# A change to a kernel

A Trainium2 kernel in Tile for eight cores. Each change is traced through the code before it is run; then its result is given, and at the end why.

## The inputs

From the reference program:

~~~python
D_MODEL = 2048
BATCH = 1
SEQ = 256
DEPTH = 1
MIX_WIDTH = D_MODEL
POOL_WINDOWS = (2, 4, 8, 16)
N_POOL_GROUPS = len(POOL_WINDOWS)
POOL_WIDTH = MIX_WIDTH // 2
POOL_GROUP_DIM = POOL_WIDTH // N_POOL_GROUPS
FOURIER_WIDTH = MIX_WIDTH - POOL_WIDTH
N_FOURIER_HEADS = 4
FOURIER_HEAD_DIM = FOURIER_WIDTH // N_FOURIER_HEADS
N_EXPERT_GROUPS = 4
EXPERTS_PER_GROUP = 4
N_EXPERTS = N_EXPERT_GROUPS * EXPERTS_PER_GROUP
TOP_K_IN_GROUP = 2
EXPERT_FF = D_MODEL // 4
RMS_EPS = 1e-6
kernel_name = "hybrid_pool_fourier_hmoe_block"
_drawn_inputs = setup_float32
def setup_float32(seed: int = 0) -> dict:
    key = jax.random.key(0)
    ks = jax.random.split(key, 20)
    f32 = jnp.float32
    nrm = lambda k, shp, fan: jax.random.normal(k, shp, f32) * (fan ** -0.5)
    return {
        "x": jax.random.normal(ks[0], (BATCH, SEQ, D_MODEL), f32),
        "g_mix": 1.0 + 0.02 * jax.random.normal(ks[1], (D_MODEL,), f32),
        "w_in": nrm(ks[2], (D_MODEL, MIX_WIDTH), D_MODEL),
        "w_pool": nrm(ks[3], (N_POOL_GROUPS, POOL_GROUP_DIM, POOL_GROUP_DIM), POOL_GROUP_DIM),
        "pool_scale": 1.0 + 0.02 * jax.random.normal(ks[4], (POOL_WIDTH,), f32),
        "w_fourier": nrm(ks[5], (N_FOURIER_HEADS, FOURIER_HEAD_DIM, FOURIER_HEAD_DIM), FOURIER_HEAD_DIM),
        "w_out": nrm(ks[6], (MIX_WIDTH, D_MODEL), MIX_WIDTH),
        "g_ffn": 1.0 + 0.02 * jax.random.normal(ks[7], (D_MODEL,), f32),
        "w_group_router": nrm(ks[8], (D_MODEL, N_EXPERT_GROUPS), D_MODEL),
        "b_group_router": 0.01 * jax.random.normal(ks[9], (N_EXPERT_GROUPS,), f32),
        "w_expert_router": nrm(ks[10], (D_MODEL, N_EXPERTS), D_MODEL),
        "b_expert_router": 0.01 * jax.random.normal(ks[11], (N_EXPERTS,), f32),
        "w_gate": nrm(ks[12], (N_EXPERTS, D_MODEL, EXPERT_FF), D_MODEL),
        "w_up": nrm(ks[13], (N_EXPERTS, D_MODEL, EXPERT_FF), D_MODEL),
        "w_down": nrm(ks[14], (N_EXPERTS, EXPERT_FF, D_MODEL), EXPERT_FF),
        "g_final": 1.0 + 0.02 * jax.random.normal(ks[15], (D_MODEL,), f32),
    }
def setup_float32(seed=0):
    import zlib
    import numpy as np
    out = dict(_drawn_inputs(seed))
    spreads = {}
    factors = {'g_mix': 3.026,
     'pool_scale': 3.107,
     'g_ffn': 4.738,
     'b_group_router': 8.0,
     'b_expert_router': 15.216,
     'g_final': 7.556}
    for name, (base, spread) in spreads.items():
        noise = np.random.default_rng([zlib.crc32(name.encode()), seed]).standard_normal(out[name].shape)
        drawn = base * np.exp(spread * noise) if base else spread * noise
        out[name] = __import__('jax').numpy.asarray(drawn.astype(out[name].dtype))
    for name, factor in factors.items():
        out[name] = (out[name] * factor).astype(out[name].dtype)
    return out
def setup_inputs():
    return {k: jnp.asarray(v).astype(jnp.bfloat16) for k, v in setup_float32(0).items()}
~~~

## The kernel

This version passes the check below. Parts that the changes do not touch are left out, as marked.

~~~python
import numpy as np
import concourse.bass as bass
from concourse import mybir
from concourse.replica_groups import get_cc_xor_peer_info
F32 = mybir.dt.float32
F16 = mybir.dt.float16
BF = mybir.dt.bfloat16
ALU = mybir.AluOpType
AF = mybir.ActivationFunctionType
AX = mybir.AxisListType
CORES = ("core_a", "core_b", "hbm")
GROUPS = [list(range(8))]
EPS = 1e-6
GCAP = 128
ECAP = 64
NEG = -3.0e38
def input_shard_spec():
    return {
        "w_in": (None, CORES),
        "w_out": (None, CORES),
        "w_pool": (("core_b", "hbm"), None, None),
        "w_fourier": (("core_b", "hbm"), None, None),
# ... lines 23 to 28 left out
    }
def _mix_constants():
    n = 256
    t = np.arange(n)
# ... lines 33 to 35 left out
    token = np.zeros((8, 128, 2, 512), np.float16)
# ... lines 37 to 49 left out
        token[core] = both.reshape(2, 128, 512).transpose(1, 0, 2).astype(np.float16)
    return token
def _core_scalars():
    pack = np.zeros((8, 128, 16), np.float32)
    for core in range(8):
        pack[core, :, 0] = 1.0 if core < 4 else 0.0
        pack[core, :, 1] = 0.0 if core < 4 else 1.0
        pack[core, :, 2] = 256.0 * (core // 2)
        pack[core, :, 4 + core // 2] = 1.0
        for e in range(2):
            pack[core, :, 8 + e] = 2 * (core % 2) + e + 1
    return pack
def kernel(tc, ins, outs):
    nc = tc.nc
    token_c = nc.inline_tensor(_mix_constants().reshape(8 * 128, 1024), name="token_mix")
    core_c = nc.inline_tensor(_core_scalars().reshape(8 * 128, 16), name="core_scalars")
    info = mybir.DependencyInfo(mybir.DependencyClass.Sync, mybir.DependencyReason.DATA)
    with tc.sbuf_pool(name="sb", bufs=1) as sb, tc.psum_pool(name="ps", bufs=2) as ps, tc.manual_schedule():
        _body(tc, nc, ins, outs, token_c, core_c, info, sb, ps)
def _body(tc, nc, ins, outs, token_c, core_c, info, sb, ps):
    V, A, T, P = nc.vector, nc.scalar, nc.tensor, nc.gpsimd
    def bank(tag, dtype=F32):
        return ps.tile([128, 512 if dtype == F32 else 1024], dtype, name="bank" + tag + str(mybir.dt.size(dtype)), tag=tag)
    x_sb = sb.tile([128, 2, 2048], BF, name="x_sb", tag="x_sb")
    w_in = sb.tile([128, 16, 256], BF, name="w_in_sb")
    w_out = sb.tile([128, 16, 256], BF, name="w_out_sb")
    xT = sb.tile([128, 16, 256], BF, name="xT")
    mix_all = sb.tile([128, 8, 2, 256], F16, name="mix_all")
    st_all = sb.tile([128, 8, 50], F32, name="st_all")
    xs_all = sb.tile([128, 8, 256], F16, name="xs_all")
    xr = sb.tile([32, 8, 256], BF, name="xr")
    nudge_all = sb.tile([128, 8, 1], F32, name="nudge_all")
    part_in = [w_in[64 * (d % 2):64 * (d % 2) + 64, 8 * (d // 2):8 * (d // 2) + 8] for d in range(4)]
    fin_all = w_out[:].rearrange("p (r a) b -> p r (a b)", a=2)
    over_in = [xT[64 * (d % 2):64 * (d % 2) + 64, 8 * (d // 2):8 * (d // 2) + 8] for d in range(4)]
    with tc.collective(
        replica_groups=GROUPS, sems=15,
        shared_outs=[mix_all[:], st_all[:], xs_all[:], xr[:], nudge_all[:], w_in[:], w_out[:], xT[:]],
    ) as cc:
        zeros = sb.tile([128, 512], BF, name="zeros")
        V.memset(zeros[:], 0.0)
        epst = sb.tile([128, 1], F32, name="epst")
        V.memset(epst[:], EPS)
        ident = sb.tile([128, 128], BF, name="ident")
        ident16 = sb.tile([128, 128], F16, name="ident16")
        ident32 = sb.tile([128, 128], F32, name="ident32")
        P.memset(ident32[:], 0.0)
        P.affine_select(out=ident32[:], in_=ident32[:], compare_op=ALU.not_equal, fill=1.0, base=0,
                        pattern=[[-1, 128]], channel_multiplier=1)
        V.tensor_copy(ident[:], ident32[:])
        V.tensor_copy(ident16[:], ident32[:])
        def warm(count):
            for _ in range(count):
                T.matmul(bank("G")[:], lhsT=zeros[:, 0:128], rhs=zeros[:], start=True, stop=True)
        warm(7)
        xv = ins["x"][0].rearrange("(p j) d -> p j d", j=2)
        wv = ins["w_in"].rearrange("(k p) c -> p k c", p=128)
        ov = ins["w_out"].rearrange("(k p) c -> p k c", p=128)
        for h in range(2):
            nc.sync.dma_start(out=x_sb[:, h], in_=xv[:, h])
        for h in range(4):
            nc.sync.dma_start(out=w_in[:, 4 * h:4 * h + 4], in_=wv[:, 4 * h:4 * h + 4])
        vecs = sb.tile([18, 128], BF, name="vecs")
        A.dma_start(out=vecs[0:16, :], in_=ins["g_mix"].rearrange("(k p) -> k p", p=128))
        A.dma_start(out=vecs[16:18, :], in_=ins["pool_scale"].rearrange("(k p) -> k p", p=128))
        std = sb.tile([128, 2], F32, name="std")
        A.activation(std[:, 0:1], epst[:], AF.Sqrt)
        pid = nc.sync.partition_id()
        token = sb.tile([128, 2, 512], F16, name="token_sb")
        nc.sync.dma_start(out=token[:].rearrange("p a b -> p (a b)"), in_=token_c[bass.ds(pid * 128, 128), :])
        wf = sb.tile([128, 2, 256], BF, name="wf")
        nc.sync.dma_start(out=wf[:], in_=ins["w_fourier"][0].rearrange("(p k) c -> p k c", k=2))
        wp = sb.tile([128, 2, 256], BF, name="wp")
        nc.sync.dma_start(out=wp[:], in_=ins["w_pool"][0].rearrange("(p k) c -> p k c", k=2))
        core = sb.tile([128, 16], F32, name="core_sb")
        nc.sync.dma_start(out=core[:], in_=core_c[bass.ds(pid * 128, 128), :])
        gB = sb.tile([128, 256], BF, name="gB")
        nc.sync.dma_start(out=gB[:], in_=ins["g_ffn"][bass.ds(pid * 256, 256)].rearrange("(o c) -> o c", o=1).to_broadcast([128, 256]))
        stream = []
        for h in range(4):
            stream.append(nc.sync.dma_start(out=w_out[:, 4 * h:4 * h + 4], in_=ov[:, 4 * h:4 * h + 4]))
        wr = sb.tile([128, 2, 20], BF, name="wr")
        P.dma_start(out=wr[:, :, 0:4], in_=ins["w_group_router"].rearrange("(k p) c -> p k c", p=128))
        P.dma_start(out=wr[:, :, 4:20], in_=ins["w_expert_router"].rearrange("(k p) c -> p k c", p=128))
        bias = sb.tile([128, 20], BF, name="bias")
        P.dma_start(out=bias[:, 0:4], in_=ins["b_group_router"].rearrange("(o c) -> o c", o=1).to_broadcast([128, 4]))
        P.dma_start(out=bias[:, 4:20], in_=ins["b_expert_router"].rearrange("(o c) -> o c", o=1).to_broadcast([128, 16]))
        gf4 = sb.tile([4, 512], BF, name="gf4")
        gv = ins["g_final"].rearrange("(q h d c) -> d q h c", q=2, h=2, d=2)
        for d in range(2):
            P.dma_start(out=gf4[2 * d:2 * d + 2].rearrange("q (h c) -> q h c", h=2), in_=gv[d])
        wg = [sb.tile([128, 16, 512], BF, name=f"wg{e}") for e in range(2)]
        wu = [sb.tile([128, 16, 512], BF, name=f"wu{e}") for e in range(2)]
        wd = [[sb.tile([128, 8, 256], BF, name=f"wd{e}{d}") for d in range(4)] for e in range(2)]
        for e in range(2):
            for dst, src in ((wg[e], ins["w_gate"]), (wu[e], ins["w_up"])):
                v = src[e].rearrange("(k p) f -> p k f", p=128)
                for h in range(8):
                    stream.append(nc.sync.dma_start(out=dst[:, 2 * h:2 * h + 2], in_=v[:, 2 * h:2 * h + 2]))
        vd = [ins["w_down"][e].rearrange("(p k) (q d c) -> p (k q) d c", k=4, q=2, d=4) for e in range(2)]
        for d in range(4):
            for k in range(2):
                for e in range(2):
                    cuts = (4, 6, 8) if (d, k, e) == (3, 1, 1) else (4 * k, 4 * k + 4)
                    for lo, hi in zip(cuts, cuts[1:]):
                        stream.append(nc.sync.dma_start(out=wd[e][d][:, lo:hi], in_=vd[e][:, lo:hi, d, :]))
        for i in range(5, len(stream)):
            tc.add_manual_dep(stream[i].ins, stream[i - 4].ins.name, info, reason="pace the weight stream")
        before = sb.tile([128, 128], BF, name="before")
        P.memset(before[:], 1.0)
        P.affine_select(out=before[:], in_=before[:], compare_op=ALU.is_gt, fill=0.0, base=0,
                        pattern=[[1, 128]], channel_multiplier=-1)
        ones = sb.tile([128, 128], BF, name="ones")
        P.memset(ones[:], 1.0)
        index4 = sb.tile([128, 4], F32, name="index4")
        P.iota(index4[:], pattern=[[1, 4]], base=0, channel_multiplier=0, allow_small_or_imprecise_dtypes=True)
        slots = sb.tile([128, 4, GCAP], F16, name="slots")
        P.iota(slots[:], pattern=[[256, 4], [1, GCAP]], base=0, channel_multiplier=0, allow_small_or_imprecise_dtypes=True)
        goff = sb.tile([128, 2, 4], BF, name="goff")
        P.iota(goff[:], pattern=[[0, 2], [256, 4]], base=0, channel_multiplier=0, allow_small_or_imprecise_dtypes=True)
        wr24 = sb.tile([128, 2, 24], F32, name="wr24")
        P.memset(wr24[:], 0.0)
        bias24 = sb.tile([128, 24], F32, name="bias24")
        P.memset(bias24[:], NEG)
        slot1 = sb.tile([128, ECAP], F16, name="slot1")
        P.iota(slot1[:], pattern=[[1, ECAP]], base=1, channel_multiplier=0, allow_small_or_imprecise_dtypes=True)
        pairs = sb.tile([128, 64], F32, name="pairs")
        P.memset(pairs[:], 1.0)
        P.affine_select(out=pairs[:], in_=pairs[:], compare_op=ALU.is_ge, fill=0.0, base=0,
                        pattern=[[-2, 64]], channel_multiplier=1)
        P.affine_select(out=pairs[:], in_=pairs[:], compare_op=ALU.is_ge, fill=0.0, base=1,
                        pattern=[[2, 64]], channel_multiplier=-1)
        quads = sb.tile([128, 2, 32, 2], F32, name="quads")
        P.tensor_tensor(quads[:].rearrange("p d t q -> p d (t q)")[:, 0].rearrange("p (t q) -> p t q", q=2),
                        pairs[:, 0:32].unsqueeze(2).to_broadcast([128, 32, 2]), pairs[:, 32:64].unsqueeze(2).to_broadcast([128, 32, 2]), ALU.add)
        P.tensor_copy(quads[:, 1], quads[:, 0])
        sel4 = sb.tile([4, 2, 32, 2], BF, name="sel4")
        P.memset(sel4[:], 0.0)
        P.affine_select(out=sel4[:], in_=sel4[:], compare_op=ALU.not_equal, fill=1.0, base=0,
                        pattern=[[-2, 2], [0, 32], [-1, 2]], channel_multiplier=1)
        selr = sb.tile([32, 4, 2, 32, 2], BF, name="selr")
        P.memset(selr[:], 1.0)
        P.affine_select(out=selr[:].rearrange("t i d s q -> t (i d) s q"), in_=selr[:].rearrange("t i d s q -> t (i d) s q"),
                        compare_op=ALU.is_equal, fill=0.0, base=0, pattern=[[0, 8], [-1, 32], [0, 2]], channel_multiplier=1)
# ... lines 194 to 196 left out
        epad = sb.tile([128, 2, 8], F32, name="epad")
        P.memset(epad[:], NEG)
        scratch = sb.tile([128, 2048], BF, name="scratch")
        ss = sb.tile([128, 2], F32, name="ss")
        wing = sb.tile([128, 16, 256], F16, name="wing", tag="wing")
        vt = sb.tile([128, 18], F32, name="vt")
        def transposes(j, h):
            pt = bank("A", BF)
            for k in range(8):
                T.transpose(pt[:, 128 * k:128 * k + 128], x_sb[:, j, 128 * (8 * h + k):128 * (8 * h + k) + 128], ident[:])
            return pt[:].rearrange("p (k t) -> p k t", k=8), xT[:, 8 * h:8 * h + 8, 128 * j:128 * j + 128]
        def scale_w_in(lo, hi):
            for k in range(lo, hi):
                V.tensor_scalar(wing[:, k], w_in[:, k], vt[:, k:k + 1], None, ALU.mult)
        for j in range(2):
            A.activation(scratch[:], x_sb[:, j], AF.Square, accum_out=ss[:, j:j + 1])
        A.activation(std[:], ss[:], AF.Sqrt, bias=epst[:], scale=1.0 / 2048)
        for h in range(2):
            src, dst = transposes(0, h)
            V.tensor_copy(dst, src)
        vp = bank("B", BF)
        T.transpose(vp[:, 0:18], vecs[:], ident[0:18, 0:18])
        V.tensor_copy(vt[:], vp[:, 0:18])
        for h in range(2):
            src, dst = transposes(1, h)
            V.tensor_copy(dst, src)
        scale_w_in(0, 12)
        for k in range(12, 16):
            A.activation(wing[:, k], w_in[:, k], AF.Copy, scale=vt[:, k:k + 1])
        rstd = sb.tile([128, 2], F32, name="rstd")
        V.reciprocal(rstd[:], std[:])
        wfm = sb.tile([128, 2, 256], BF, name="wfm")
        V.tensor_scalar(wfm[:], wf[:], core[:, 1:2], None, ALU.mult)
        out_scale = sb.tile([128, 2], F32, name="out_scale")
        V.tensor_scalar(out_scale[:], vt[:, 16:18], core[:, 0:1], core[:, 1:2], ALU.mult, ALU.add)
        u16 = sb.tile([128, 2, 256], F16, name="u16")
        pu = [bank("B") for _ in range(2)]
        for k in range(16):
            for j in range(2):
                T.matmul(pu[j][:, 0:256], lhsT=xT[:, k, 128 * j:128 * j + 128], rhs=wing[:, k], start=(k == 0), stop=(k == 15))
        V.tensor_scalar(u16[:, 0], pu[0][:, 0:256], rstd[:, 0:1], None, ALU.mult)
        A.activation(u16[:, 1], pu[1][:, 0:256], AF.Copy, scale=rstd[:, 1:2])
        w12 = sb.tile([128, 2, 2, 256], F16, name="w12")
        for which in range(2):
# ... lines 241 to 251 left out
        ab = sb.tile([128, 2, 512], F16, name="ab", tag="ab")
# ... lines 253 to 260 left out
        mixed = sb.tile([128, 2, 256], F16, name="mixed")
# ... lines 262 to 269 left out
        for i in range(2):
            inc = cc.remote_dma_broadcast_einops(mix_all[:, :, i], mixed[:, i], remote_sem=cc.sems[i], repeat="R p t -> S p R t")
            cc.wait_inc(cc.sems[i], inc, acquire=[mix_all[:, :, i]])
        warm(8)
        pid_pe = T.partition_id()
        px = [bank("C") for _ in range(2)]
        x2g = sb.tile([128, 2, 256], F32, name="x2g", tag="x2g")
        x2b = sb.tile([128, 2, 256], BF, name="x2b")
        stats = sb.tile([128, 50], F32, name="stats")
# ... lines 279 to 282 left out
        x2T = sb.tile([128, 4, 128], F32, name="x2T", tag="x2T")
# ... lines 284 to 293 left out
        for j in range(2):
# ... lines 295 to 298 left out
            if j == 0:
                A.copy(dst, pT[:, 0:256])
                for i in range(2):
                    A.activation(scratch[:, 0:256], px[i][:, 0:256], AF.Square, accum_out=stats[:, 48 + i:49 + i])
            else:
                V.tensor_copy(dst, pT[:, 0:256])
        for j in range(2):
            for i in range(2):
                T.matmul(pr[:, 24 * j:24 * j + 24], lhsT=x2T[:, 2 * j + i], rhs=wr24[:, i], start=(i == 0), stop=(i == 1))
        V.tensor_copy(stats[:, 0:48], pr[:, 0:48])
        inc = cc.remote_dma_broadcast_einops(st_all[:], stats[:], remote_sem=cc.sems[2], repeat="R p c -> S p R c")
        cc.wait_inc(cc.sems[2], inc, acquire=[st_all[:]])
        for j in range(2):
            A.copy(x2b[:, j], px[j][:, 0:256])
        inc = cc.remote_dma_broadcast_einops(xr[:], x2b[:], remote_sem=cc.sems[3], rearrange="R (S a) j c -> S (a j) R c")
        cc.wait_inc(cc.sems[3], inc, acquire=[xr[:]])
        warm(16)
        st = sb.tile([128, 50], F32, name="st")
        stv = st_all[:].rearrange("p r c -> p c r")
        V.tensor_reduce(st[:, 48:50], stv[:, 48:50], AX.X, ALU.add)
        std2 = sb.tile([128, 2], F32, name="std2")
        A.activation(std2[:], st[:, 48:50], AF.Sqrt, bias=epst[:], scale=1.0 / 2048)
        V.tensor_reduce(st[:, 0:48], stv[:, 0:48], AX.X, ALU.add)
        rstd2 = sb.tile([128, 2], F32, name="rstd2")
        V.reciprocal(rstd2[:], std2[:])
        h2 = sb.tile([128, 2, 256], F16, name="h2")
        for j in range(2):
            A.activation(h2[:, j], x2g[:, j], AF.Copy, scale=rstd2[:, j:j + 1])
        lg = sb.tile([128, 2, 24], F32, name="lg")
        for j in range(2):
            V.scalar_tensor_tensor(lg[:, j], st[:, 24 * j:24 * j + 24], rstd2[:, j:j + 1], bias24[:], ALU.mult, ALU.add)
        def ranked(values, name):
            top = sb.tile([128, 2, 8], F32, name=name + "_top")
            at = sb.tile([128, 2, 8], mybir.dt.uint32, name=name + "_at")
            for j in range(2):
                V.max(top[:, j], values[:, j])
            for j in range(2):
                V.max_index(at[:, j], top[:, j], values[:, j])
            return top, at
        gtop, gat = ranked(lg[:, :, 0:8], "g")
        ghot = sb.tile([128, 2, 4], BF, name="ghot")
        V.tensor_tensor(ghot[:], index4[:].unsqueeze(1).to_broadcast([128, 2, 4]), gat[:, :, 0:1].to_broadcast([128, 2, 4]), ALU.is_equal)
        sel = sb.tile([128, 2, 4, 4], F32, name="sel")
# ... lines 342 to 348 left out
        sidg = sb.tile([128, 2, 4], F32, name="sidg")
        V.tensor_tensor(sidg[:], pp[:, 0:8].rearrange("p (a b) -> p a b", a=2), ghot[:], ALU.mult)
        sid = sb.tile([128, 2], F32, name="sid")
        V.tensor_reduce(sid[:], sidg[:], AX.X, ALU.add)
        gath = sb.tile([128, 2, 512], F16, name="gath", tag="gath")
        for j in range(2):
            V.tensor_scalar(gath[:, j], slots[:].rearrange("p g s -> p (g s)"), sid[:, j:j + 1], None, ALU.is_equal)
        xs = sb.tile([128, 4, 2, 256], F16, name="xs", tag="xs")
# ... lines 357 to 370 left out
        inc = cc.remote_dma_broadcast_einops(xs_all[:], xs[:].rearrange("p g h c -> p (g h) c"), remote_sem=cc.sems[4],
                                             rearrange="R p S c -> S p R c")
        cc.wait_inc(cc.sems[4], inc, acquire=[xs_all[:]])
        etop, eat = ranked(epad, "e")
        warm(2)
        px3 = [bank("C") for _ in range(2)]
# ... lines 377 to 381 left out
        cg = sb.tile([128, 2, 4], F32, name="cg")
        V.tensor_tensor(cg[:], ghot[:], core[:, 4:8].unsqueeze(1).to_broadcast([128, 2, 4]), ALU.mult)
        ing = sb.tile([128, 2], F32, name="ing")
        V.tensor_reduce(ing[:], cg[:], AX.X, ALU.add)
        which1 = sb.tile([128, 2, 2], F32, name="which1")
        V.tensor_tensor(which1[:], core[:, 8:10].unsqueeze(1).to_broadcast([128, 2, 2]), ing[:].unsqueeze(2).to_broadcast([128, 2, 2]), ALU.mult)
        V.tensor_scalar(which1[:], which1[:], 1.0, None, ALU.subtract)
        hit = sb.tile([128, 2, 2, 2], F32, name="hit")
        V.tensor_tensor(hit[:], eat[:, :, 0:2].unsqueeze(2).to_broadcast([128, 2, 2, 2]),
                        which1[:].unsqueeze(3).to_broadcast([128, 2, 2, 2]), ALU.is_equal)
        mem = sb.tile([128, 2, 2], BF, name="mem")
# ... lines 393 to 396 left out
        mine = sb.tile([128, 2], F32, name="mine")
        V.tensor_scalar(mine[:], sid[:], core[:, 2:3], None, ALU.subtract)
        owng = sb.tile([128, 2, GCAP], F16, name="owng")
        for j in range(2):
            V.tensor_scalar(owng[:, j], slots[:, 0], mine[:, j:j + 1], None, ALU.is_equal)
        pos1 = sb.tile([128, 2, 2], F32, name="pos1")
        V.scalar_tensor_tensor(pos1[:], pe[:, 0:4].rearrange("p (a b) -> p a b", a=2), 1.0, mem[:], ALU.add, ALU.mult)
        own = sb.tile([128, 2, 2, ECAP], F16, name="own")
# ... lines 405 to 411 left out
        g2 = sb.tile([128, 128], F16, name="g2")
        V.tensor_copy(g2[:], pg2[:, 0:128])
        xg = sb.tile([128, 16, 128], F16, name="xg", tag="xg")
# ... lines 415 to 424 left out
        gexp = sb.tile([128, 2, 4], F32, name="gexp")
        V.tensor_tensor(gexp[:], lg[:, :, 0:4], gtop[:, :, 0:1].to_broadcast([128, 2, 4]), ALU.subtract)
        A.activation(gexp[:], gexp[:], AF.Exp)
        ew = sb.tile([128, 2, 2], F32, name="ew")
        V.tensor_tensor(ew[:], etop[:, :, 0:2], etop[:, :, 0:1].to_broadcast([128, 2, 2]), ALU.subtract)
        A.activation(ew[:], ew[:], AF.Exp)
        tiny = sb.tile([128, 1], F32, name="tiny")
        A.activation(tiny[:], epst[:], AF.Silu)
        gsum = sb.tile([128, 2], F32, name="gsum")
        V.tensor_reduce(gsum[:], gexp[:], AX.X, ALU.add)
        esum = sb.tile([128, 2], F32, name="esum")
        V.tensor_reduce(esum[:], ew[:], AX.X, ALU.add)
        den = sb.tile([128, 2], F32, name="den")
        V.tensor_tensor(den[:], esum[:], gsum[:], ALU.mult)
        rden = sb.tile([128, 2], F32, name="rden")
        V.reciprocal(rden[:], den[:])
        V.tensor_tensor(ew[:], ew[:], rden[:].unsqueeze(2).to_broadcast([128, 2, 2]), ALU.mult)
        hw = sb.tile([128, 2, 2, 2], F32, name="hw")
        V.tensor_tensor(hw[:], hit[:], ew[:].unsqueeze(2).to_broadcast([128, 2, 2, 2]), ALU.mult)
        comb = sb.tile([128, 2, 2], F32, name="comb")
        V.tensor_reduce(comb[:], hw[:], AX.X, ALU.add)
        wown = sb.tile([128, 2, 2, ECAP], BF, name="wown")
# ... lines 447 to 449 left out
        hots = sb.tile([128, 2, 4, 2], F32, name="hots")
        V.tensor_tensor(hots[:], index4[:].unsqueeze(1).unsqueeze(3).to_broadcast([128, 2, 4, 2]),
                        eat[:, :, 0:2].unsqueeze(2).to_broadcast([128, 2, 4, 2]), ALU.is_equal)
        hc = sb.tile([128, 2, 4], F32, name="hc")
        V.tensor_reduce(hc[:], hots[:], AX.X, ALU.add)
        full = sb.tile([128, 2, 4, 4], BF, name="full")
        V.tensor_tensor(full[:], ghot[:].unsqueeze(3).to_broadcast([128, 2, 4, 4]), hc[:].unsqueeze(2).to_broadcast([128, 2, 4, 4]), ALU.mult)
        act = sb.tile([128, 4, 2, ECAP], BF, name="act")
        sil = sb.tile([128, 2, 4, ECAP], F32, name="sil")
        cb = sb.tile([128, 2, ECAP], F32, name="cb")
        cnt = sb.tile([128, 1], F32, name="cnt")
        cnti = sb.tile([128, 1], mybir.dt.int32, name="cnti")
        scaT = sb.tile([128, 2, 128], F16, name="scaT")
        gfin = sb.tile([128, 512], F32, name="gfin", tag="x2T")
        def gate_up(e, w, tag):
            acc = bank(tag)
            for k in range(16):
                for f in range(4):
                    T.matmul(acc[:, ECAP * f:ECAP * f + ECAP], lhsT=w[:, k].rearrange("p (a f) -> p f a", f=4)[:, f],
                             rhs=xg[:, k, ECAP * e:ECAP * e + ECAP], start=(k == 0 and f == 0), stop=(k == 15), skip_group_check=True)
            return acc
        def activate(e, up):
            V.tensor_tensor(sil[:, e], sil[:, e], cb[:, e].unsqueeze(1).to_broadcast([128, 4, ECAP]), ALU.mult)
            V.tensor_tensor(act[:, :, e], sil[:, e], up[:, 0:256].rearrange("p (a b) -> p a b", a=4), ALU.mult)
        part = sb.tile([128, 4, 2, 2, 256], BF, name="part", tag="wing")
        ga = gate_up(0, wg[0], "B")
# ... lines 476 to 480 left out
            T.matmul(cbp[:, 0:128], lhsT=ones[:], rhs=wown[:, j].rearrange("p a b -> p (a b)"), start=(j == 0), stop=(j == 1))
        V.tensor_copy(cb[:].rearrange("p a b -> p (a b)"), cbp[:, 0:128])
        A.activation(sil[:, 1].rearrange("p a b -> p (a b)"), ga[:, 0:256], AF.Silu)
        A.activation(tiny[:], epst[:], AF.Sqrt)
        activate(0, up0)
        pst = bank("A", F16)
        for j in range(2):
            T.transpose(pst[:, 128 * j:128 * j + 128], own[:, j].rearrange("p a b -> p (a b)"), ident16[:])
        A.copy(scaT[:].rearrange("p a b -> p (a b)"), pst[:, 0:256])
        pc = bank("A")
        for j in range(2):
# ... lines 492 to 496 left out
        pgf = bank("A")
        T.matmul(pgf[:], lhsT=sel4[:].rearrange("q d a b -> q (d a b)"), rhs=gf4[:], start=True, stop=True)
        A.copy(gfin[:], pgf[:])
        y2 = sb.tile([128, 4, 512], BF, name="y2", tag="x_sb")
        ss3 = sb.tile([128, 2], F32, name="ss3")
        x3g = sb.tile([128, 512], F32, name="x3g")
        def down(d, ks, py):
            for k in ks:
                for e in range(2):
                    T.matmul(py[ECAP * e:ECAP * e + ECAP, :], lhsT=act[:, k, e], rhs=wd[e][d][:, 2 * k:2 * k + 2],
                             start=(k == 0), stop=(k == (1 if d == 3 else 3)))
        def down_tokens(e, ks):
            for j in range(2):
                for k in ks:
                    T.matmul(po[j][:], lhsT=actD[:, e, k - 2, 128 * j:128 * j + 128], rhs=wd[e][3][:, 2 * k:2 * k + 2],
                             start=(e == 0 and k == 2), stop=(e == 1 and k == 3), skip_group_check=True)
        def to_tokens(d, after=None):
            for j in range(2):
                pt = bank("BG"[j])
                T.matmul(pt[:], lhsT=scaT[:, j], rhs=y2[:, d], start=True, stop=True)
                dst = part[:, d, j].rearrange("p a b -> p (a b)")
                if j == 0:
                    V.tensor_copy(dst, pt[:])
                else:
                    A.copy(dst, pt[:])
            exchange(d, part_in, cc.sems[5 + d], 0, 256, after=after)
        def exchange(d, dest, sem, lo, hi, wait=True, after=None):
            inc = cc.remote_dma_broadcast_einops(dest[d][:, :, lo:hi], part[:, d, :, :, lo:hi].rearrange("p j q c -> p (j q) c"), remote_sem=sem,
                                                 rearrange="R (S a) b c -> S (a b) R c")
            if after is not None:
                tc.add_manual_dep(cc.last_trigger.ins, after.ins.name, info, reason="the weights first")
            if wait:
                cc.wait_inc(sem, inc, acquire=[dest[d][:, :, lo:hi]])
            return inc
        def add_parts(d, lo=0, hi=256):
            o = 64 * (d % 2)
            for r in range(8):
                T.matmul(px3[d // 2][o:o + 64, lo:hi], lhsT=ident[o:o + 64, o:o + 64], rhs=part_in[d][:, r, lo:hi],
                         start=False, stop=(r == 7), skip_group_check=True)
        def square_parts(h):
            cols = slice(256 * h, 256 * h + 256)
            A.activation(scratch[:, cols], px3[h][:, 0:256], AF.Square, accum_out=ss3[:, h:h + 1])
            V.tensor_tensor(x3g[:, cols], px3[h][:, 0:256], gfin[:, cols], ALU.mult)
        py = bank("A")
        down(0, range(2), py)
        pat = bank("A", BF)
        for k in range(2, 4):
            T.transpose(pat[:, 128 * k - 256:128 * k - 128], act[:, k].rearrange("p e s -> p (e s)"), ident[:])
        actS = sb.tile([128, 2, 128], BF, name="actS")
        V.tensor_copy(actS[:].rearrange("p k f -> p (k f)"), pat[:, 0:256])
        down(0, range(2, 4), py)
        A.copy(y2[:, 0], py[:])
        py = bank("A")
        down(1, range(2), py)
        to_tokens(0)
        actD = sb.tile([128, 2, 2, 256], BF, name="actD", tag="xs")
        pd = [bank("BG"[e]) for e in range(2)]
        for k in range(2):
            for e in range(2):
                T.matmul(pd[e][:, 256 * k:256 * k + 256], lhsT=actS[64 * e:64 * e + 64, k],
                         rhs=scaT[64 * e:64 * e + 64].rearrange("p j t -> p (j t)"), start=True, stop=True)
        V.tensor_copy(actD[:, 0].rearrange("p k t -> p (k t)"), pd[0][:])
        A.copy(actD[:, 1].rearrange("p k t -> p (k t)"), pd[1][:])
        down(1, range(2, 4), py)
        V.tensor_copy(y2[:, 1], py[:])
        py = bank("A")
        down(2, range(2), py)
        to_tokens(1)
        down(2, range(2, 4), py)
        V.tensor_copy(y2[:, 2], py[:])
        po = [bank("BG"[j]) for j in range(2)]
        to_tokens(2, after=stream[-1])
        py = bank("A")
        down(3, range(2), py)
        A.copy(y2[:, 3], py[:])
        down_tokens(0, range(2, 4))
        for j in range(2):
            T.matmul(po[j][:], lhsT=scaT[:, j], rhs=y2[:, 3], start=False, stop=False, skip_group_check=True)
        down_tokens(1, range(2, 3))
        pair = sb.tile([128, 4, 256], BF, name="pair", tag="gath")
        V.tensor_tensor(pair[:], w_in[:, 0:4], w_in[:, 4:8], ALU.add)
        V.tensor_tensor(pair[:, 0:2], pair[:, 0:2], pair[:, 2:4], ALU.add)
        down_tokens(1, range(3, 4))
        for r in range(2):
            T.matmul(px3[0][:, 0:256], lhsT=ident[:], rhs=pair[:, r], start=False, stop=(r == 1), skip_group_check=True)
        for lo, hi, sem in ((0, 128, 8), (128, 256, 14)):
            V.tensor_copy(part[:, 3, 0, :, lo:hi], po[0][:].rearrange("p (q c) -> p q c", q=2)[:, :, lo:hi])
            A.copy(part[:, 3, 1, :, lo:hi], po[1][:].rearrange("p (q c) -> p q c", q=2)[:, :, lo:hi])
            exchange(3, part_in, cc.sems[sem], lo, hi)
        fin = sb.tile([128, 2, 256], BF, name="fin")
        def finish():
            square_parts(0)
            add_parts(2)
            for lo, hi in ((0, 128), (128, 256)):
                add_parts(3, lo, hi)
            square_parts(1)
            pss = bank("B")
            for m in range(2):
                T.matmul(pss[:, 0:1], lhsT=quads[:].rearrange("p d a b -> p (d a b)"), rhs=ss3[:, m:m + 1], start=(m == 0), stop=(m == 1))
            std3 = sb.tile([128, 1], F32, name="std3")
            A.activation(std3[:], pss[:, 0:1], AF.Sqrt, bias=epst[:], scale=1.0 / 2048)
            rstd3 = sb.tile([128, 1], F32, name="rstd3")
            V.reciprocal(rstd3[:], std3[:])
            V.tensor_scalar(fin[:, 0], x3g[:, 0:256], rstd3[:], None, ALU.mult)
            A.activation(fin[:, 1], x3g[:, 256:512], AF.Copy, scale=rstd3[:])
        count = nc.values_load(cnti[0:1, 0:1], min_val=0, max_val=256)
        with tc.If(count > ECAP, preferred_fallthrough_block=False) as enough:
            over = sb.tile([128, 2, 2], F32, name="over")
            overg = sb.tile([128, 2], F32, name="overg")
            V.tensor_scalar(over[:], pos1[:], float(ECAP), None, ALU.is_gt)
            V.tensor_scalar(overg[:], mine[:], float(GCAP), None, ALU.is_ge)
            V.tensor_tensor(over[:], over[:], overg[:].unsqueeze(2).to_broadcast([128, 2, 2]), ALU.max)
            V.tensor_tensor(over[:], over[:], comb[:], ALU.mult)
            hT = sb.tile([128, 2, 2, 128], F16, name="hT", tag="xs")
            ph = bank("B", F16)
            for i in range(2):
                for j in range(2):
                    T.transpose(ph[:, 128 * (2 * i + j):128 * (2 * i + j) + 128], h2[:, j, 128 * i:128 * i + 128], ident16[:])
            A.copy(hT[:].rearrange("p i j t -> p (i j t)"), ph[:, 0:512])
            inc = cc.remote_dma_broadcast_einops(mix_all[:], hT[:].rearrange("p i j t -> p i (j t)"), remote_sem=cc.sems[10],
                                                 repeat="R p i t -> S p R i t")
            cc.wait_inc(cc.sems[10], inc, acquire=[mix_all[:]])
            actT = sb.tile([128, 2, 4, 2, 128], BF, name="actT", tag="xg")
            silo = sb.tile([128, 512], F32, name="silo", tag="ab")
            acto = sb.tile([128, 512], BF, name="acto", tag="gath")
# ... lines 622 to 635 left out
            for d in range(4):
                for j in range(2):
                    pf = bank("AB"[j])
                    for n in range(8):
                        e, k = divmod(n, 4)
                        T.matmul(pf[:], lhsT=actT[:, e, k, j], rhs=wd[e][d][:, 2 * k:2 * k + 2], start=(n == 0), stop=(n == 7))
                    if j == 0:
                        V.tensor_copy(part[:, d, j].rearrange("p a b -> p (a b)"), pf[:])
                    else:
                        A.copy(part[:, d, j].rearrange("p a b -> p (a b)"), pf[:])
            sent = 0
            for d in range(4):
                sent += exchange(d, over_in, cc.sems[11], 0, 256, wait=False)
            cc.wait_inc(cc.sems[11], sent, acquire=[xT[:]])
            osum = sb.tile([128, 2, 256], F32, name="osum", tag="x2g")
            V.tensor_reduce(osum[:], xT[:].rearrange("p (h r) c -> p h c r", h=2), AX.X, ALU.add)
            osum16 = sb.tile([128, 512], BF, name="osum16")
            V.tensor_copy(osum16[:], osum[:].rearrange("p h c -> p (h c)"))
            for d in range(2):
                T.matmul(px3[d][:, 0:256], lhsT=ident[:], rhs=osum16[:, 256 * d:256 * d + 256], start=False, stop=False, skip_group_check=True)
            A.activation(tiny[:], epst[:], AF.Sqrt)
            finish()
        with enough.Else():
            finish()
        inc = cc.remote_dma_broadcast_einops(nudge_all[:], epst[:], remote_sem=cc.sems[12], repeat="R p c -> S p R c")
        cc.wait_inc(cc.sems[12], inc, acquire=[nudge_all[:]])
        for arm in tc.SwitchCoreId([mybir.EngineType.Pool]):
            rank = arm.logical % 8
            to = get_cc_xor_peer_info(arm.logical, rank, node_id_4=arm.node_id_4)
            for half in range(2):
                cc.remote_dma(fin_all[:, rank, 256 * half:256 * half + 256], fin[:, half], remote_sem=cc.sems[(9, 13)[half]],
                              pid=to.peer_pid, routing_id=to.peer_routing_id, dma_engine_mask=to.peer_dma_mask)
            if rank == 0:
                masks = [get_cc_xor_peer_info(arm.logical + r, r, node_id_4=arm.node_id_4).peer_dma_mask for r in range(8)]
                for half in range(2):
                    cc.wait_inc(cc.sems[(9, 13)[half]], sum(bin(m).count("1") for m in masks), acquire=[fin_all[:, :, 256 * half:256 * half + 256]])
    ov = outs[0][0].rearrange("(r t) (q h d c) -> h d (t q) r c", r=8, q=2, h=2, d=2)
    for half in range(2):
        for d, eng in ((0, nc.sync), (1, nc.scalar)):
            eng.dma_start(out=ov[half, d], in_=fin_all[64 * d:64 * d + 64, :, 256 * half:256 * half + 256])
~~~

## The check

Each version is built for the chip and then run in the instruction-level simulator with its race detector on. The run must end, and the outputs must be finite and agree with the reference within bounds. A version can fail by a data race, a semaphore race, a deadlock, NaN or inf, wrong values, a read of memory that it has not written, or a refusal by the build. The simulator fills memory that was never written with NaN and refuses most reads of bytes that still belong to an earlier tile. Tile gives a tile its slot at its first write; tiles of one tag take their slots in the order in which the code first writes them, while other ready work may be reordered; a deadlock over slots is found when the kernel is built.

## Change 1, to the kernel above

~~~diff
--- before.py
+++ after.py
@@ -83,7 +83,7 @@
     fin_all = w_out[:].rearrange("p (r a) b -> p r (a b)", a=2)
     over_in = [xT[64 * (d % 2):64 * (d % 2) + 64, 8 * (d // 2):8 * (d // 2) + 8] for d in range(4)]
     with tc.collective(
-        replica_groups=GROUPS, sems=15,
+        replica_groups=GROUPS, sems=17,
         shared_outs=[mix_all[:], st_all[:], xs_all[:], xr[:], nudge_all[:], w_in[:], w_out[:], xT[:]],
     ) as cc:
         zeros = sb.tile([128, 512], BF, name="zeros")
@@ -112,10 +112,10 @@
         vecs = sb.tile([18, 128], BF, name="vecs")
         A.dma_start(out=vecs[0:16, :], in_=ins["g_mix"].rearrange("(k p) -> k p", p=128))
         A.dma_start(out=vecs[16:18, :], in_=ins["pool_scale"].rearrange("(k p) -> k p", p=128))
-        std = sb.tile([128, 2], F32, name="std")
-        A.activation(std[:, 0:1], epst[:], AF.Sqrt)
+        rstd = sb.tile([128, 2], F32, name="rstd")
+        A.activation(rstd[:, 0:1], epst[:], AF.Abs_reciprocal_sqrt)
         pid = nc.sync.partition_id()
-        token = sb.tile([128, 2, 512], F16, name="token_sb")
+        token = sb.tile([128, 2, 512], F16, name="token_sb", tag="token")
         nc.sync.dma_start(out=token[:].rearrange("p a b -> p (a b)"), in_=token_c[bass.ds(pid * 128, 128), :])
         wf = sb.tile([128, 2, 256], BF, name="wf")
         nc.sync.dma_start(out=wf[:], in_=ins["w_fourier"][0].rearrange("(p k) c -> p k c", k=2))
@@ -148,11 +148,9 @@
                     stream.append(nc.sync.dma_start(out=dst[:, 2 * h:2 * h + 2], in_=v[:, 2 * h:2 * h + 2]))
         vd = [ins["w_down"][e].rearrange("(p k) (q d c) -> p (k q) d c", k=4, q=2, d=4) for e in range(2)]
         for d in range(4):
-            for k in range(2):
-                for e in range(2):
-                    cuts = (4, 6, 8) if (d, k, e) == (3, 1, 1) else (4 * k, 4 * k + 4)
-                    for lo, hi in zip(cuts, cuts[1:]):
-                        stream.append(nc.sync.dma_start(out=wd[e][d][:, lo:hi], in_=vd[e][:, lo:hi, d, :]))
+            blocks = [(0, 0, 4), (1, 0, 4), (0, 4, 8), (1, 4, 8)] if d < 3 else [(0, 0, 4), (0, 4, 8), (1, 0, 4), (1, 4, 6), (1, 6, 8)]
+            for e, lo, hi in blocks:
+                stream.append(nc.sync.dma_start(out=wd[e][d][:, lo:hi], in_=vd[e][:, lo:hi, d, :]))
         for i in range(5, len(stream)):
             tc.add_manual_dep(stream[i].ins, stream[i - 4].ins.name, info, reason="pace the weight stream")
         before = sb.tile([128, 128], BF, name="before")
@@ -182,6 +180,7 @@
         quads = sb.tile([128, 2, 32, 2], F32, name="quads")
         P.tensor_tensor(quads[:].rearrange("p d t q -> p d (t q)")[:, 0].rearrange("p (t q) -> p t q", q=2),
                         pairs[:, 0:32].unsqueeze(2).to_broadcast([128, 32, 2]), pairs[:, 32:64].unsqueeze(2).to_broadcast([128, 32, 2]), ALU.add)
+        P.tensor_scalar(quads[:, 0], quads[:, 0], 1.0 / 2048, None, ALU.mult)
         P.tensor_copy(quads[:, 1], quads[:, 0])
         sel4 = sb.tile([4, 2, 32, 2], BF, name="sel4")
         P.memset(sel4[:], 0.0)
@@ -210,7 +209,7 @@
                 V.tensor_scalar(wing[:, k], w_in[:, k], vt[:, k:k + 1], None, ALU.mult)
         for j in range(2):
             A.activation(scratch[:], x_sb[:, j], AF.Square, accum_out=ss[:, j:j + 1])
-        A.activation(std[:], ss[:], AF.Sqrt, bias=epst[:], scale=1.0 / 2048)
+        A.activation(rstd[:], ss[:], AF.Abs_reciprocal_sqrt, bias=epst[:], scale=1.0 / 2048)
         for h in range(2):
             src, dst = transposes(0, h)
             V.tensor_copy(dst, src)
@@ -223,8 +222,6 @@
         scale_w_in(0, 12)
         for k in range(12, 16):
             A.activation(wing[:, k], w_in[:, k], AF.Copy, scale=vt[:, k:k + 1])
-        rstd = sb.tile([128, 2], F32, name="rstd")
-        V.reciprocal(rstd[:], std[:])
         wfm = sb.tile([128, 2, 256], BF, name="wfm")
         V.tensor_scalar(wfm[:], wf[:], core[:, 1:2], None, ALU.mult)
         out_scale = sb.tile([128, 2], F32, name="out_scale")
@@ -316,11 +313,9 @@
         st = sb.tile([128, 50], F32, name="st")
         stv = st_all[:].rearrange("p r c -> p c r")
         V.tensor_reduce(st[:, 48:50], stv[:, 48:50], AX.X, ALU.add)
-        std2 = sb.tile([128, 2], F32, name="std2")
-        A.activation(std2[:], st[:, 48:50], AF.Sqrt, bias=epst[:], scale=1.0 / 2048)
+        rstd2 = sb.tile([128, 2], F32, name="rstd2")
+        A.activation(rstd2[:], st[:, 48:50], AF.Abs_reciprocal_sqrt, bias=epst[:], scale=1.0 / 2048)
         V.tensor_reduce(st[:, 0:48], stv[:, 0:48], AX.X, ALU.add)
-        rstd2 = sb.tile([128, 2], F32, name="rstd2")
-        V.reciprocal(rstd2[:], std2[:])
         h2 = sb.tile([128, 2, 256], F16, name="h2")
         for j in range(2):
             A.activation(h2[:, j], x2g[:, j], AF.Copy, scale=rstd2[:, j:j + 1])
@@ -481,7 +476,7 @@
             T.matmul(cbp[:, 0:128], lhsT=ones[:], rhs=wown[:, j].rearrange("p a b -> p (a b)"), start=(j == 0), stop=(j == 1))
         V.tensor_copy(cb[:].rearrange("p a b -> p (a b)"), cbp[:, 0:128])
         A.activation(sil[:, 1].rearrange("p a b -> p (a b)"), ga[:, 0:256], AF.Silu)
-        A.activation(tiny[:], epst[:], AF.Sqrt)
+        A.activation(tiny[:], epst[:], AF.Abs_reciprocal_sqrt)
         activate(0, up0)
         pst = bank("A", F16)
         for j in range(2):
@@ -500,16 +495,15 @@
         y2 = sb.tile([128, 4, 512], BF, name="y2", tag="x_sb")
         ss3 = sb.tile([128, 2], F32, name="ss3")
         x3g = sb.tile([128, 512], F32, name="x3g")
-        def down(d, ks, py):
+        def down(d, ks, py, experts=(0, 1), last=3):
             for k in ks:
-                for e in range(2):
+                for e in experts:
                     T.matmul(py[ECAP * e:ECAP * e + ECAP, :], lhsT=act[:, k, e], rhs=wd[e][d][:, 2 * k:2 * k + 2],
-                             start=(k == 0), stop=(k == (1 if d == 3 else 3)))
-        def down_tokens(e, ks):
+                             start=(k == 0), stop=(k == last))
+        def down_tokens(k):
             for j in range(2):
-                for k in ks:
-                    T.matmul(po[j][:], lhsT=actD[:, e, k - 2, 128 * j:128 * j + 128], rhs=wd[e][3][:, 2 * k:2 * k + 2],
-                             start=(e == 0 and k == 2), stop=(e == 1 and k == 3), skip_group_check=True)
+                T.matmul(po[j][:], lhsT=actD[:, k - 2, 128 * j:128 * j + 128], rhs=wd[1][3][:, 2 * k:2 * k + 2],
+                         start=(k == 2), stop=(k == 3), skip_group_check=True)
         def to_tokens(d, after=None):
             for j in range(2):
                 pt = bank("BG"[j])
@@ -549,54 +543,51 @@
         py = bank("A")
         down(1, range(2), py)
         to_tokens(0)
-        actD = sb.tile([128, 2, 2, 256], BF, name="actD", tag="xs")
-        pd = [bank("BG"[e]) for e in range(2)]
+        actD = sb.tile([128, 2, 256], BF, name="actD", tag="xs")
+        pd = bank("G")
         for k in range(2):
-            for e in range(2):
-                T.matmul(pd[e][:, 256 * k:256 * k + 256], lhsT=actS[64 * e:64 * e + 64, k],
-                         rhs=scaT[64 * e:64 * e + 64].rearrange("p j t -> p (j t)"), start=True, stop=True)
-        V.tensor_copy(actD[:, 0].rearrange("p k t -> p (k t)"), pd[0][:])
-        A.copy(actD[:, 1].rearrange("p k t -> p (k t)"), pd[1][:])
+            T.matmul(pd[:, 256 * k:256 * k + 256], lhsT=actS[64:128, k],
+                     rhs=scaT[64:128].rearrange("p j t -> p (j t)"), start=True, stop=True)
+        A.copy(actD[:].rearrange("p k t -> p (k t)"), pd[:])
         down(1, range(2, 4), py)
         V.tensor_copy(y2[:, 1], py[:])
         py = bank("A")
         down(2, range(2), py)
-        to_tokens(1)
+        to_tokens(1, after=stream[-1])
         down(2, range(2, 4), py)
         V.tensor_copy(y2[:, 2], py[:])
+        py = bank("A")
+        down(3, range(2), py, experts=(0,))
+        to_tokens(2, after=stream[-1])
         po = [bank("BG"[j]) for j in range(2)]
-        to_tokens(2, after=stream[-1])
-        py = bank("A")
-        down(3, range(2), py)
+        down(3, range(2, 4), py, experts=(0,))
+        down(3, range(2), py, experts=(1,), last=1)
         A.copy(y2[:, 3], py[:])
-        down_tokens(0, range(2, 4))
+        down_tokens(2)
         for j in range(2):
             T.matmul(po[j][:], lhsT=scaT[:, j], rhs=y2[:, 3], start=False, stop=False, skip_group_check=True)
-        down_tokens(1, range(2, 3))
-        pair = sb.tile([128, 4, 256], BF, name="pair", tag="gath")
-        V.tensor_tensor(pair[:], w_in[:, 0:4], w_in[:, 4:8], ALU.add)
-        V.tensor_tensor(pair[:, 0:2], pair[:, 0:2], pair[:, 2:4], ALU.add)
-        down_tokens(1, range(3, 4))
-        for r in range(2):
-            T.matmul(px3[0][:, 0:256], lhsT=ident[:], rhs=pair[:, r], start=False, stop=(r == 1), skip_group_check=True)
+        down_tokens(3)
         for lo, hi, sem in ((0, 128, 8), (128, 256, 14)):
             V.tensor_copy(part[:, 3, 0, :, lo:hi], po[0][:].rearrange("p (q c) -> p q c", q=2)[:, :, lo:hi])
             A.copy(part[:, 3, 1, :, lo:hi], po[1][:].rearrange("p (q c) -> p q c", q=2)[:, :, lo:hi])
             exchange(3, part_in, cc.sems[sem], lo, hi)
+        pair = sb.tile([128, 4, 256], BF, name="pair", tag="token")
+        V.tensor_tensor(pair[:], w_in[:, 0:4], w_in[:, 4:8], ALU.add)
+        V.tensor_tensor(pair[:, 0:2], pair[:, 0:2], pair[:, 2:4], ALU.add)
         fin = sb.tile([128, 2, 256], BF, name="fin")
         def finish():
+            add_parts(2)
+            for r in range(2):
+                T.matmul(px3[0][:, 0:256], lhsT=ident[:], rhs=pair[:, r], start=False, stop=(r == 1), skip_group_check=True)
             square_parts(0)
-            add_parts(2)
             for lo, hi in ((0, 128), (128, 256)):
                 add_parts(3, lo, hi)
             square_parts(1)
             pss = bank("B")
             for m in range(2):
                 T.matmul(pss[:, 0:1], lhsT=quads[:].rearrange("p d a b -> p (d a b)"), rhs=ss3[:, m:m + 1], start=(m == 0), stop=(m == 1))
-            std3 = sb.tile([128, 1], F32, name="std3")
-            A.activation(std3[:], pss[:, 0:1], AF.Sqrt, bias=epst[:], scale=1.0 / 2048)
             rstd3 = sb.tile([128, 1], F32, name="rstd3")
-            V.reciprocal(rstd3[:], std3[:])
+            A.activation(rstd3[:], pss[:, 0:1], AF.Abs_reciprocal_sqrt, bias=epst[:])
             V.tensor_scalar(fin[:, 0], x3g[:, 0:256], rstd3[:], None, ALU.mult)
             A.activation(fin[:, 1], x3g[:, 256:512], AF.Copy, scale=rstd3[:])
         count = nc.values_load(cnti[0:1, 0:1], min_val=0, max_val=256)
@@ -653,23 +644,24 @@
             V.tensor_copy(osum16[:], osum[:].rearrange("p h c -> p (h c)"))
             for d in range(2):
                 T.matmul(px3[d][:, 0:256], lhsT=ident[:], rhs=osum16[:, 256 * d:256 * d + 256], start=False, stop=False, skip_group_check=True)
-            A.activation(tiny[:], epst[:], AF.Sqrt)
+            A.activation(tiny[:], epst[:], AF.Abs_reciprocal_sqrt)
             finish()
         with enough.Else():
             finish()
         inc = cc.remote_dma_broadcast_einops(nudge_all[:], epst[:], remote_sem=cc.sems[12], repeat="R p c -> S p R c")
         cc.wait_inc(cc.sems[12], inc, acquire=[nudge_all[:]])
+        pieces = [(half, slice(64 * d, 64 * d + 64), (9, 13, 15, 16)[2 * half + d]) for half in range(2) for d in range(2)]
         for arm in tc.SwitchCoreId([mybir.EngineType.Pool]):
             rank = arm.logical % 8
             to = get_cc_xor_peer_info(arm.logical, rank, node_id_4=arm.node_id_4)
-            for half in range(2):
-                cc.remote_dma(fin_all[:, rank, 256 * half:256 * half + 256], fin[:, half], remote_sem=cc.sems[(9, 13)[half]],
+            for half, rows, sem in pieces:
+                cc.remote_dma(fin_all[rows, rank, 256 * half:256 * half + 256], fin[rows, half], remote_sem=cc.sems[sem],
                               pid=to.peer_pid, routing_id=to.peer_routing_id, dma_engine_mask=to.peer_dma_mask)
             if rank == 0:
                 masks = [get_cc_xor_peer_info(arm.logical + r, r, node_id_4=arm.node_id_4).peer_dma_mask for r in range(8)]
-                for half in range(2):
-                    cc.wait_inc(cc.sems[(9, 13)[half]], sum(bin(m).count("1") for m in masks), acquire=[fin_all[:, :, 256 * half:256 * half + 256]])
+                for half, rows, sem in pieces:
+                    cc.wait_inc(cc.sems[sem], sum(bin(m).count("1") for m in masks), acquire=[fin_all[rows, :, 256 * half:256 * half + 256]])
     ov = outs[0][0].rearrange("(r t) (q h d c) -> h d (t q) r c", r=8, q=2, h=2, d=2)
-    for half in range(2):
-        for d, eng in ((0, nc.sync), (1, nc.scalar)):
-            eng.dma_start(out=ov[half, d], in_=fin_all[64 * d:64 * d + 64, :, 256 * half:256 * half + 256])
+    for half, rows, sem in pieces:
+        d = rows.start // 64
+        (nc.sync, nc.scalar)[d].dma_start(out=ov[half, d], in_=fin_all[rows, :, 256 * half:256 * half + 256])
~~~

### Trace

1. Hunks in order.
 - `sems=17`: two more semaphores, indices 15 and 16.
 - `rstd` replaces `std`; it is written by `Abs_reciprocal_sqrt`, first in column 0 and later in full. `token` gets the tag "token".
 - Weight stream: the wd blocks are reordered at d=3.
 - `quads[:, 0]` is multiplied by 1/2048 in place on GpSimd.
 - `std2` and the reciprocal go; `rstd2` comes from ScalarE. The `tiny` preloads change function.
 - `down` gains `experts` and `last`; `down_tokens(k)` serves expert 1 only.
 - `actD` shrinks to [128,2,256]; `pd` is one G bank.
 - `to_tokens(1)` also gets `after=stream[-1]`; `po` is created after `to_tokens(2)`.
 - `pair` moves after exchange 3, to tag "token"; its matmuls move into `finish()`, which is reordered.
 - `std3` and its reciprocal go.
 - The last remote DMA becomes four pieces of 64 rows on sems 9, 13, 15, 16, with four waits and four stores.

2. Semaphores. The printed uses are sems 0 to 14; the new tuple `(9, 13, 15, 16)[2 * half + d]` gives (0,0)→9, (0,1)→13, (1,0)→15, (1,1)→16. Index 16 is the last of 17, and none repeats. The Trainium skill gives 256 semaphores per core; a smaller limit of the collective helper is not shown.

3. `rstd`: is it written before it is read? `A.activation(rstd[:, 0:1], epst[:], ...)` warms the table, then `A.activation(rstd[:], ss[:], ..., scale=1.0 / 2048)` writes both columns after the two Square accumulations. The readers come later: `u16[:, 0]` on V and `u16[:, 1]` on A. The value is 1/sqrt(ss/2048+eps), with a positive argument, so the absolute value changes nothing. `rstd2` is the same over `st[:, 48:50]`, which V reduces first. The old names `std`, `std2` and `std3` have no printed reader left.
   Accuracy: the Trainium skill's ScalarE page warns of `Rsqrt` and `Reciprocal`, and does not say anything of this function. Each result only scales rows, so a small relative error would be shared by a row. It could flip a near-tied expert choice only if logits were almost equal. This remains a modest risk.

4. `quads`. `P.tensor_scalar(quads[:, 0], quads[:, 0], 1.0 / 2048, ...)` stands between the add and the copy to `quads[:, 1]`, all on Pool. Each core of the Q7 reads only its own partitions, in and out being the same ones, and SBUF is legal for GpSimd. 2^-11 is exact in F32. `rstd3` then uses bias eps and no scale: (sum/2048)+eps, the same as before. The scaling is applied once, since `quads[:, 1]` is copied after it.

5. Weight stream count. Formerly per d: 4 blocks, plus one extra at d=3, so 17. Now 3·4+5 = 17. The total is 4+32+17 = 53 either way. The d=3 blocks are e0: 0–4, 4–8; e1: 0–4, 4–6, 6–8. Full cover. The last element is `wd[1][3][:, 6:8]`, read by `down_tokens(3)`.

6. `after=stream[-1]` in `to_tokens(1)`: can the trigger wait in a cycle? The stream waits on `stream[i - 4]` and fills its own weight tiles, whose slots nothing else takes. It never depends on an exchange. The trigger of exchange 1 thus waits for DMA 52, which completes on its own. On every core the same holds, so the remote waits on sem 6 are met. No T, V or A work before `finish()` reads part_in[1] except `pair`, now after the part-3 copies. No cycle.

7. `down(3, ...)` accumulation. Trip 1: experts (0,), k=0 start, k=1, neither stops (last=3), on py[0:64]. After `to_tokens(2)`: k=2, k=3 stop. Then experts (1,), last=1: k=0 start, k=1 stop, on py[64:128]. Does the second start clear expert 0's bits? The Trainium skill's PSUM page says a start clears the bank on the written quadrants only; 64:128 is quadrants 2 and 3, and the other group is finished anyway. Data is kept. So y2[0:64, 3] is expert 0 over k=0..3, and y2[64:128, 3] is expert 1 over k=0,1.

8. The missing part is expert 1, k=2,3. `pat` transposes `act[:, k]` to rows (e s), so `actS[64:128, k]` is expert 1. `pd[:, 256 * k:...]` with lhsT [64,128] and rhs `scaT[64:128]` [64,256] gives [128,256] per k: 512 F32 columns, one bank. Start at k=1 clears the bits of columns 0–255 too, but nothing accumulates there later. Both operands begin at partition 64, so the row group agrees. `A.copy` flattens to `actD` 512 elements; PSUM to SBUF is legal.
   `down_tokens(2)`: `actD[:, 0, 128j:]`, `wd[1][3][:, 4:6]`, start. Then `scaT[:, j]` by `y2[:, 3]`, start False. Then `down_tokens(3)`: `actD[:, 1]`, `[:, 6:8]`, stop. Sum = expert 0 whole + expert 1 (0,1) + expert 1 (2,3). Each term once. The closure `po` is bound before the first call.

9. PSUM slots, two per tag. B: pt of to_tokens 0, 1, 2, po[0], then pss (or ph). G: pt0, pd, pt1, pt2, po[1]. Each tile's release is a V or A read depending on earlier T work. For instance po[1] needs pt1's slot, released by the A copy for j=1, which precedes A's `y2[:, 3]` copy. A: py0, pat, py1, py2, py3; py3 needs py1's slot, released by `V.tensor_copy(y2[:, 1], py[:])` before T reaches `to_tokens(1)`. T then waits for V's y2[:, 2], which needs only `down(2, ...)` before it. No circular wait.

10. `pair` in the token slot: [128,4,256] BF is 2048 bytes; token [128,2,512] F16 is 2048. Does something still need token? Its reads lie in the left-out mixing lines before `mixed`; no printed later line names it, and the overflow lines 622 to 635 are left out. Why move at all: `acto` takes tag "gath" inside the If, and `finish()` now reads `pair` after that; with "token" the two no longer meet. `V.tensor_tensor(pair[:], w_in[:, 0:4], w_in[:, 4:8], ...)` reads parts 0 and 1, acquired by the waits on sems 5 and 6 in their exchanges.

11. `finish()` order. `add_parts(2)` → px3[1][0:64]. Pair matmuls → px3[0], r=1 stops. `square_parts(0)` reads px3[0] after both. `add_parts(3)` writes px3[1][64:128], a different bank from the one A and V read. `square_parts(1)` follows. In the overflow arm the osum matmuls (`stop=False`) come before `finish()`, so the group of px3[0] closes after them. Both arms hold the pair matmuls once; none is left outside. Part 0 and 1 are summed over r: pair[:,0:2] = (0+4)+(2+6) and (1+5)+(3+7), all eight.

12. Final pieces. `fin[rows, half]` to `fin_all[rows, rank, ...]`, rows 0:64 or 64:128: disjoint targets covering the old one. Each sem receives one DMA from each of eight ranks; the wait is still the sum of the mask bits. Could halving the partitions change the increment? The old waits count mask bits, not partitions, and the mask argument is unchanged; the helper's inner count is not printed. Sems are separate per piece, so no wait can be met by another piece's increments. The stores read `fin_all[rows, :, ...]`, exactly the acquired region, with d = 0 or 1 picking `ov[half, d]` and its queue. The nudge exchange still precedes.

13. Space does not grow: actD sits in a slot held by xs, pair shares token's slot, small tiles go.

14. Weighing. No step found a fault. The riskiest new access is `pair` read in both arms from the token slot, closed by `tag="token"` beside `acto`'s own "gath". Residual risk is the new activation function and the helper's count for 64-row remote DMAs. The forecast is that the version passes.

Verdict before the run: it passes the check (chance of passing: 85 in 100).

### Result

The version passed the check.

## Why change 1 passed

A near version deadlocked:

~~~text
concourse.bass_interp.DeadlockException: Deadlock detected!
Tile acto_1131 (needed by I-1167, InstTensorScalarPtr from kernel.py::626) is waiting for a slot of tag 'gath' of pool 'sb' (bufs=1); all of that tag's slots are held by pair_1095.
If the tiles on a line above must be live at the same time, raise bufs= for their tag or give some of them another tag.
Core 0, ins I-1169, InstMatmult from kernel.py::629 deadlocked waiting for instruction I-1167, InstTensorScalarPtr from kernel.py::626 to complete in instruction I-1169
Core 0, ins I-1170, InstMatmult from kernel.py::629 deadlocked waiting for instruction I-1167, InstTensorScalarPtr from kernel.py::626 to complete in instruction I-1170
[cut]
~~~

From that version to this one (the hunks that bear on the fault; 6 others are left out):

~~~diff
--- before.py
+++ after.py
@@ -113,8 +113,8 @@
         A.dma_start(out=vecs[0:16, :], in_=ins["g_mix"].rearrange("(k p) -> k p", p=128))
         A.dma_start(out=vecs[16:18, :], in_=ins["pool_scale"].rearrange("(k p) -> k p", p=128))
-        std = sb.tile([128, 2], F32, name="std")
-        A.activation(std[:, 0:1], epst[:], AF.Sqrt)
+        rstd = sb.tile([128, 2], F32, name="rstd")
+        A.activation(rstd[:, 0:1], epst[:], AF.Abs_reciprocal_sqrt)
         pid = nc.sync.partition_id()
-        token = sb.tile([128, 2, 512], F16, name="token_sb")
+        token = sb.tile([128, 2, 512], F16, name="token_sb", tag="token")
         nc.sync.dma_start(out=token[:].rearrange("p a b -> p (a b)"), in_=token_c[bass.ds(pid * 128, 128), :])
         wf = sb.tile([128, 2, 256], BF, name="wf")
@@ -576,5 +572,5 @@
             A.copy(part[:, 3, 1, :, lo:hi], po[1][:].rearrange("p (q c) -> p q c", q=2)[:, :, lo:hi])
             exchange(3, part_in, cc.sems[sem], lo, hi)
-        pair = sb.tile([128, 4, 256], BF, name="pair", tag="gath")
+        pair = sb.tile([128, 4, 256], BF, name="pair", tag="token")
         V.tensor_tensor(pair[:], w_in[:, 0:4], w_in[:, 4:8], ALU.add)
         V.tensor_tensor(pair[:, 0:2], pair[:, 0:2], pair[:, 2:4], ALU.add)
~~~

The place that could break is the slot under `pair`. This change makes `pair` live longer: its matmuls moved into `finish()`, which the overflow arm calls at its end, after `acto` has been written.

In the near version `pair` still had `tag="gath"`, and `acto` has that tag too, in a pool with bufs=1. `acto` could get the slot only after `pair`'s last read. That read stood in `finish()`, behind matmuls that wait for `acto`'s own data. The message does not name that read, but it names the slot and the wait: `acto_1131` waits for a slot of 'gath', "held by pair_1095", and InstMatmult I-1169 waits for I-1167, which needs `acto`.

The line that prevents it is `pair = sb.tile([128, 4, 256], BF, name="pair", tag="token")`, with `tag="token"` given to the token tile. Both are 2048 bytes per partition, and no printed line names `token` after its load; its readers are in left-out lines. In the kernel before the change `pair` also used "gath", but its matmuls ran before the `tc.If`, so the slot was free before either arm.

The deciding rule, from the message and Tile's slot rule, is that a one-slot tag cannot hold two tiles whose lives overlap.

The trace in hindsight. The forecast was right. Step 10 decided it: it asked why the tag moved and named `acto` on "gath" inside the If with `finish()` reading `pair` afterwards. That the pair would deadlock was left unsaid there; the message supplies it.

Step 9 lists "B: pt of to_tokens 0, 1, 2, po[0]" only from `to_tokens` on; earlier B tiles such as `vp`, `pu` and `ga` are left off, but the order it gives is right and its conclusion holds.

Step 10 rested on left-out lines for token's last reader, step 12 on the helper's inner count, step 3 on the accuracy of `Abs_reciprocal_sqrt`. The pass settles these three for the simulator; on a chip, not run.

To carry over. When a tile's last read moves into a function called at the end of a conditional arm, check at least every tile first written in that arm under the same one-slot tag, since the slot is not freed before that moved read.
